# A change to a kernel

A Trainium2 kernel in raw Bass. Each change is traced through the code before it is run; then its result is given, and at the end why.

## The inputs

From the reference program:

~~~python
D_MODEL = 1024
BATCH = 1
SEQ = 512
DEPTH = 2
ATT_HEADS = 8
ATT_KV_GROUPS = 2
ATT_HPG = ATT_HEADS // ATT_KV_GROUPS
HEAD_DIM = 64
D_ATT = ATT_HEADS * HEAD_DIM
D_KV = ATT_KV_GROUPS * HEAD_DIM
N_BRANCH = 3
CMP_LEN = 32
CMP_STRIDE = 16
CMP_HIDDEN = 256
SLC_BLOCK = 64
SLC_TOPN = 16
WINDOW = 512
Q_BLOCK = 128
SEL_FORCE = 1.0e4
REL_BUCKETS = 32
REL_MAX_DIST = 128
GMLP_GROUPS = 4
GMLP_GROUP_DIM = 64
D_GMLP = GMLP_GROUPS * GMLP_GROUP_DIM
GMLP_CHUNK = 128
SSM_HEADS = 4
SSM_HEAD_DIM = 64
D_SSM = SSM_HEADS * SSM_HEAD_DIM
SSM_GROUPS = 2
SSM_STATE = 128
SSM_CONV = 4
SSM_CHUNK = 256
D_XBC = D_SSM + 2 * SSM_GROUPS * SSM_STATE
D_MIX = D_ATT + D_GMLP + D_SSM
D_ATT_IN = D_ATT + 6 * D_KV + ATT_HEADS * N_BRANCH
D_GMLP_IN = 2 * D_GMLP
D_SSM_IN = D_SSM + D_XBC + SSM_HEADS
D_IN = D_ATT_IN + D_GMLP_IN + D_SSM_IN
D_FF = 2816
N_SUB = 3
ALPHA = (2 * DEPTH) ** 0.25
BETA = (8 * DEPTH) ** -0.25
LN_EPS = 1e-5
_first_inputs = first_inputs
D_MIX_2 = D_MODEL
def setup_inputs(seed=0):
    out = dict(first_inputs(seed))
    for name, value in second_inputs(seed + 1).items():
        if name != "x":
            out[name + "_2"] = value
    return out
def setup_inputs(seed=0):
    import zlib
    import numpy as np
    out = dict(_drawn_inputs(seed))
    spreads = {}
    factors = {'dn_norm_g_2': 5.558, 'sc_norm_g_2': 3.063, 'norm2_g_2': 2.956, 'final_norm_g_2': 2.863}
    for name, (base, spread) in spreads.items():
        noise = np.random.default_rng([zlib.crc32(name.encode()), seed]).standard_normal(out[name].shape)
        drawn = base * np.exp(spread * noise) if base else spread * noise
        out[name] = __import__('jax').numpy.asarray(drawn.astype(out[name].dtype))
    for name, factor in factors.items():
        out[name] = (out[name] * factor).astype(out[name].dtype)
    return out
~~~

## The kernel

This version passes the check below. Parts that the changes do not touch are left out, as marked.

~~~python
import math
from collections import namedtuple
from contextlib import ExitStack, contextmanager
import numpy as np
import concourse.bass as bass
from concourse import mybir
F32 = mybir.dt.float32
F32R = mybir.dt.float32r
ALU = mybir.AluOpType
ACT = mybir.ActivationFunctionType
AX = mybir.AxisListType
P = 128
T = 512
TT = T // P
D = 1024
DT = D // P
F = 2816
FT = F // P
DEPTH = 2
ALPHA = (2 * DEPTH) ** 0.25
LN_EPS = 1e-5
RMS_EPS = 1e-6
HEADS, GROUPS, HD = 8, 2, 64
HPG = HEADS // GROUPS
KV = GROUPS * HD
N_BRANCH = 3
CMP_LEN, CMP_STRIDE, CMP_HID = 32, 16, 256
N_CMP = (T - CMP_LEN) // CMP_STRIDE + 1
BUCKETS, MAX_DIST = 32, 128
Q_OFF = 0
KC_OFF = HEADS * HD
VW_OFF = KC_OFF + 5 * KV
GATE_OFF = KC_OFF + 6 * KV
GMLP_OFF = GATE_OFF + HEADS * N_BRANCH
D_GMLP, GG, GGD = 256, 4, 64
Z_OFF = GMLP_OFF + 2 * D_GMLP
D_SSM, SH, SG, NSTATE, SCONV = 256, 4, 2, 128, 4
XBC_OFF = Z_OFF + D_SSM
D_XBC = D_SSM + 2 * SG * NSTATE
XT = D_XBC // P
DT_OFF = XBC_OFF + D_XBC
D_IN = DT_OFF + SH
MASKED = -1.0e30
FLOOR = -1.0e29
DH, DHD, DCONV = 4, 128, 4
DW = DH * DHD
SCW, SCCONV = 512, 3
SCT = SCW // P
W2_COLS = 4 * DW + 2 * DH + 3 * SCW
LEVELS = 7
def rel_bucket_onehot():
    dist = T - 1 - np.arange(T + P)
    n = np.maximum(dist, 0)
    exact = BUCKETS // 2
    nf = np.maximum(n, 1).astype(np.float32)
    large = exact + (np.log(nf / exact) / math.log(MAX_DIST / exact) * (BUCKETS - exact)).astype(np.int32)
    bucket = np.where(n < exact, n, np.minimum(large, BUCKETS - 1))
    out = np.zeros((BUCKETS + 1, T + P), np.float32)
    seen = dist >= 0
    out[bucket[seen], np.nonzero(seen)[0]] = 1
    out[BUCKETS, ~seen] = 1
    return np.roll(out, 1 - P, axis=1)
def triangle():
    return (np.arange(T + P * 3)[None, :] - P * 3 >= np.arange(P)[:, None]).astype(np.float32)
def level_masks():
    i = np.arange(P)
    out = np.zeros((P, LEVELS, P), np.float32)
    for n in range(LEVELS):
        m = 1 << n
        out[:, n, :] = ((i[:, None] // (2 * m) == i[None, :] // (2 * m))
                        & ((i // m) % 2 == 0)[:, None] & ((i // m) % 2 == 1)[None, :])
    return out
class Memory:
    pass
class Ahead:
# ... lines 76 to 89 stand in the diff
    return lambda name, *shape: memory.enter_context(nc.sbuf_tensor(prefix + name, [P, *shape], F32))
PITCH = 256
def rounded(nc, memory, prefix):
    return lambda name, *shape: memory.enter_context(nc.sbuf_tensor(prefix + name, [P, *shape], F32R, align_bytes=PITCH))
def product(pe, out, stationary, moving, first, last):
    (sh, sl), (mh, ml) = stationary, moving
    pe.matmul(out, sh, mh, start=first, stop=False, skip_group_check=True)
    pe.matmul(out, sh, ml, start=False, stop=False, skip_group_check=True)
    return pe.matmul(out, sl, mh, start=False, stop=last, skip_group_check=True)
def low_part(dve, low, value, high):
    return dve.tensor_tensor(low, value, high.bitcast(F32), ALU.subtract)
def chain(engine, sem):
    done = [0]
    def link(instruction):
        done[0] += 1
        instruction.then_inc(sem, 1)
        engine.wait_ge(sem, done[0])
        return instruction
    return link
def setup(nc, M, I, ahead, hid):
    order = [2, 0, 3, 1]
    with stage(nc, "setup", "consts tri_landed onehot x_landed rel_landed mask_row turned copied tape_ready tape_copied "
               "c_landed c_ready vectors_landed vectors_turned vectors_copied "
               "ada0 ada1 ada2 ada3 ada4 ada5 ada6 ada7 ada_mac ada_partial ada_column mod_chain mod_ready h_value h_high h_ready") as (block, S), ExitStack() as memory:
        sb = tensors(nc, memory, "s_")
        onehot, relx, vectors = sb("onehot", T + P), sb("relx", HEADS), sb("vectors", DEPTH, P)
        flat = hid[:].rearrange("p f n -> p (f n)")
        tape = flat[:, KEPT * T:KEPT * T + HEADS * (T + P)].rearrange("p (h n) -> p h n", h=HEADS)
        ada, part = sb("ada_chunks", 4, DT, T), sb("ada_part", 2, T)
        xT, h, mod = hid[:, 0:DT, :], sb("h", 4, T), sb("mod", 2 * DT)
        ada_landed = [S.ada0, S.ada1, S.ada2, S.ada3, S.ada4, S.ada5, S.ada6, S.ada7]
        @block.sync
        def _(sp):
            with nc.allow_non_contiguous_dma(reason="one vector as columns"):
                sp.dma_start(M.ccol[:], I.c[0].rearrange("(k p) -> p k", p=P)).then_inc(S.c_landed, 16)
            sp.dma_start(M.ident[:], const(nc, np.eye(P), "c_ident")).then_inc(S.consts, 16)
            sp.dma_start(M.ones[:], const(nc, np.ones((P, P)), "c_ones")).then_inc(S.consts, 16)
            for i in range(TT):
                sp.dma_start(M.xr[:, i, :], I.x[0, i * P:(i + 1) * P, :]).then_inc(S.x_landed, 16)
            for l in range(DEPTH):
                sp.dma_start(vectors[0:72, l, :], I.ada_b[l].rearrange("(r n) -> r n", n=P)).then_inc(S.vectors_landed, 16)
                sp.dma_start(vectors[72:96, l, :], I.ln_g[l].rearrange("s (d n) -> (s d) n", n=P)).then_inc(S.vectors_landed, 16)
                sp.dma_start(vectors[96:120, l, :], I.ln_b[l].rearrange("s (d n) -> (s d) n", n=P)).then_inc(S.vectors_landed, 16)
            sp.dma_start(onehot[0:BUCKETS + 1, :], const(nc, rel_bucket_onehot(), "c_bucket")).then_inc(S.onehot, 16)
            sp.dma_start(relx[0:BUCKETS, :], I.rel_bias).then_inc(S.rel_landed, 16)
            sp.dma_start(M.tri[:], const(nc, triangle(), "c_tri")).then_inc(S.tri_landed, 16)
            sp.wait_ge(S.ada_partial, 2)
            ahead.load(sp)
            sp.wait_ge(S.tape_copied, 2 * HEADS)
            sp.dma_start(M.tape_dram.rearrange("h p n -> p h n"), tape).then_inc(M.tape_stored, 16)
            sp.wait_ge(S.tri_landed, 16)
        @block.gpsimd
        def _(pool):
            for n, c in enumerate(order):
                for k in (0, 4):
                    pool.dma_start(ada[:, n, k:k + 4], I.ada_w[0].rearrange("(k p) n -> p k n", p=P)[:, k:k + 4, T * c:T * (c + 1)]
                                   ).then_inc(ada_landed[2 * n + k // 4], 16)
        @block.tensor
        def _(pe):
            pe.wait_ge(S.consts, 32)
            pe.wait_ge(S.x_landed, 16 * TT)
            for d in range(DT):
                if d >= 4:
                    pe.wait_ge(S.copied, d - 3)
                for i in range(TT):
                    mm = pe.transpose(M.ps[:, d % 4, i * P:(i + 1) * P], M.xr[:, i, d * P:(d + 1) * P], M.ident[:])
                mm.then_inc(S.turned, 1)
            pe.wait_ge(S.vectors_landed, 16 * 3 * DEPTH)
            for l in range(DEPTH):
                mm = pe.transpose(M.ps[:, 6, P * l:P * l + 120], vectors[0:120, l, :], M.ident[0:120, 0:120])
            mm.then_inc(S.vectors_turned, 1)
            def ada_column(n):
                c = order[n]
                pe.wait_ge(S.ada_partial, n + 1)
                for q in range(T // P):
                    mm = pe.matmul(M.ps[:, 7, 4 * c + q:4 * c + q + 1], part[:, n % 2, q * P:(q + 1) * P], M.ones[:, 0:1], start=True, stop=True)
                mm.then_inc(S.ada_column, 1)
            def tape_rows(h):
                row = relx[0:BUCKETS + 1, h:h + 1].to_broadcast([BUCKETS + 1, P])
                if h >= 2:
# ... lines 170 to 261 left out
        self.M, self.I, self.pieces = M, I, len(columns) * (DT // ADA_K)
# ... lines 263 to 338 left out
        self.nc, self.M, self.I, self.boundary = nc, M, I, boundary
# ... lines 340 to 349 left out
        M, I, b = self.M, self.I, self.boundary
# ... lines 351 to 550 left out
        self.M, self.I, self.layer, self.sub = M, I, layer, sub
# ... lines 552 to 565 left out
    for which, w in enumerate((w_gate, w_up)):
# ... lines 567 to 570 left out
def ffn(nc, M, I, tag, w_gate, w_up, w_down, boundary, mine, ahead=None, ada=None, residual=None, hid=None):
# ... lines 572 to 574 left out
    with ExitStack() as memory, stage(nc, tag, signals, mine) as (block, S):
# ... lines 576 to 589 left out
        landed = mine.landed
        view = lambda w, s: w[:, s].rearrange("p (w k n) -> p w k n", w=2, k=DT)
        @block.sync
        def _(sp):
# ... lines 594 to 606 left out
            if ahead is not None:
                sp.wait_ge(S.wide_split, FT - 1)
                ahead.load(sp)
# ... lines 610 to 751 left out
class Chunks:
    WIDTH = 256
    def __init__(self, nc, memory, tag, M, pieces, landed, counted=0):
        self.counted = counted
        self.M, self.pieces, self.landed = M, pieces, landed
# ... lines 757 to 760 left out
    def load_all(self, sp, S, first, ahead):
# ... lines 762 to 767 left out
        if ahead is not None:
            sp.wait_ge(S.w_split, len(self.pieces) - 1)
            ahead.load(sp)
# ... lines 771 to 790 left out
def project(nc, M, I, tag, chunks, tiles, others=(), mine=None, ahead=None, dve_steps=None, act_steps=None, residual=None, pe_steps=None,
# ... lines 792 to 798 left out
    with ExitStack() as memory, stage(nc, tag, signals, mine) as (block, S):
# ... lines 800 to 803 left out
        def _(sp):
            W.load_all(sp, S, 2, ahead)
# ... lines 806 to 911 left out
def mixer1_project(nc, M, A, I, l, mine, ahead, residual):
# ... lines 913 to 923 left out
    project(nc, M, I, f"proj1_{l}", mixer1_part(I.w_in[l], EARLY), mixer1_tiles(A, EARLY), others=others, mine=mine, ahead=ahead,
# ... lines 925 to 945 left out
def mixer1_attend(nc, M, A, I, l, mine, ahead):
# ... lines 947 to 955 left out
    signals = ("scores biased shifted probs turned first_copied second_copied pv mixed norm_chain product act_evacuated dve_evacuated "
               "cleared conv_chain convolved dt_chain dt_size dt_exp dt_plus dt_ln" + SPLIT_SIGNALS)
    with ExitStack() as memory, stage(nc, f"attn_{l}", signals, mine) as (block, S):
# ... lines 959 to 970 left out
        def _(sp):
# ... lines 972 to 975 left out
            ahead.load(sp)
# ... lines 977 to 1086 left out
        def _(dve):
# ... lines 1088 to 1128 left out
            def convolve(c):
                dve.wait_ge(S.dve_evacuated, evacuated(c))
                dve.wait_ge(S.cleared, 2)
# ... lines 1132 to 1154 left out
            dve.memset(A.raw[:, :, 0:SCONV - 1], 0.0).then_inc(S.cleared, 1)
            dve.memset(A.blk[:, :, :, :, N_CMP:], 0.0).then_inc(S.cleared, 1)
# ... lines 1157 to 1186 left out
def mixer1_rest(nc, M, A, I, l, mine, ahead):
# ... lines 1188 to 1191 left out
    with ExitStack() as memory, stage(
# ... lines 1193 to 1203 left out
        landed = mine.landed
# ... lines 1205 to 1208 left out
        def _(sp):
# ... lines 1210 to 1213 left out
            ahead.load(sp)
# ... lines 1215 to 1560 left out
def mix_out(nc, M, I, tag, mixes, turned, w_out, boundary, mine, ahead):
# ... lines 1562 to 1564 left out
    with ExitStack() as memory, stage(nc, tag, signals, mine) as (block, S):
# ... lines 1566 to 1574 left out
        def _(sp):
# ... lines 1576 to 1578 left out
            if ahead is not None:
                sp.wait_ge(S.rows_split, down.n)
                ahead.load(sp)
# ... lines 1582 to 1634 left out
def mixer1(nc, M, I, l, mine, ahead):
    with ExitStack() as outer:
# ... lines 1637 to 1665 left out
        mix_out(nc, M, I, f"out1_{l}", [A.mix, A.mix_local], None, I.w_out[l], Boundary("ln", l, 1), rows_ahead, ahead)
# ... lines 1667 to 1672 left out
def mixer2_project(nc, M, A, I, l, mine, ahead):
# ... lines 1674 to 1769 left out
    project(nc, M, I, f"proj2_{l}", mixer2_chunks(I.w_in_2[l]), tiles, others=others, mine=mine, ahead=ahead,
# ... lines 1771 to 1780 left out
def mixer2_delta(nc, M, A, I, l, mine, ahead):
# ... lines 1782 to 1784 left out
    with ExitStack() as memory, stage(nc, f"delta_{l}", "sums chain gains gain_exp g_rows diff decay rows_exp q_scaled kk qk "
# ... lines 1786 to 1790 left out
        landed = mine.landed
# ... lines 1792 to 1810 left out
        def _(sp):
# ... lines 1812 to 1815 left out
            ahead.load(sp)
# ... lines 1817 to 2062 left out
                n, i = u // TT, u % TT
                b = first_bank(u)
                if n == 0:
                    dve.wait_ge(S.t1, u + 1)
                    dve.tensor_tensor(heads(X[:, i]), eye, heads(M.ps[:, b]), ALU.subtract).then_inc(S.xy_ready, 1)
                else:
                    dve.wait_ge(S.xy_ready, u - TT + 1)
                    dve.wait_ge(S.x_up, u - TT + 1)
                    if n < LEVELS - 1:
                        dve.tensor_tensor(X[:, i], X[:, i], M.ps[:, b + 1], ALU.subtract)
                    dve.tensor_tensor(Y[:, i], Y[:, i], M.ps[:, b], ALU.subtract).then_inc(S.xy_ready, 1)
            mask(0)
            mask(1)
            evacuate(TT - 1)
            for u in range(UNITS):
                if u + 2 < UNITS:
                    mask(u + 2)
                update(u)
                if u >= 3 and u % 2 and 4 + (u - 3) // 2 < len(sequence):
                    evacuate(4 + (u - 3) // 2)
            for i in range(TT):
                dve.wait_ge(S.u_ready, i + 1)
                dve.tensor_copy(A.u[:, i], M.ps[:, first_bank(UNITS + i)]).then_inc(S.u_copied, 1)
            def output(i):
                dve.wait_ge(S.o, i + 1)
                dve.tensor_copy(A.mix[:, i, :], M.ps[:, 1 + i % 2]).then_inc(S.o_copied, 1)
            state, vn = heads(A.state[:]), A.v_new[:]
            for i in range(TT):
                if i:
                    dve.wait_ge(S.ws, i)
                    dve.tensor_tensor(vn, A.u[:, i], M.ps[:, 0], ALU.subtract).then_inc(S.v_new, 1)
                if i < TT - 1:
                    dve.wait_ge(S.s_add, i + 1)
                    if i:
                        dve.wait_ge(S.o, i + 1)
                        dve.wait_ge(S.s_ready, i)
                        link(dve.tensor_tensor(state, state, cols(A.gain[:, 32:48], i), ALU.mult))
                        dve.tensor_tensor(A.state[:], A.state[:], M.ps[:, 3], ALU.add).then_inc(S.s_ready, 1)
                    else:
                        dve.tensor_copy(A.state[:], M.ps[:, 3]).then_inc(S.s_ready, 1)
                output(i)
            dve.wait_ge(S.o_copied, TT)
            o = A.mix[:].rearrange("p i (h d) -> p (i h) d", h=DH)
            sq = A.BT[:].rearrange("p i (h d) -> p (i h) d", h=DH)
            link(dve.tensor_tensor(sq, o, o, ALU.mult))
            link(dve.tensor_reduce(A.root[:], sq, AX.X, ALU.add))
            dve.tensor_scalar(A.root[:], A.root[:], 1.0 / DHD, RMS_EPS, ALU.mult, ALU.add).then_inc(S.root_in, 1)
            link(dve.tensor_tensor(o, o, A.silz[:].rearrange("p i (h d) -> p (i h) d", h=DH), ALU.mult))
            link(dve.tensor_tensor(o, o, A.norm_g[:].unsqueeze(1).to_broadcast([P, TT * DH, DHD]), ALU.mult))
            dve.wait_ge(S.root_ready, 1)
            link(dve.reciprocal(A.root[:], A.root[:]))
            link(dve.tensor_tensor(o, o, A.root[:].unsqueeze(2).to_broadcast([P, TT * DH, DHD]), ALU.mult))
def mixer2(nc, M, I, l, mine, ahead):
    with ExitStack() as outer:
        A = Memory()
        A.layer = l
        sb = tensors(nc, outer, f"b{l}_")
        A.mix, A.scT = sb("mix", TT, DW), sb("scT", SCT, T)
        rows_ahead = out_ahead(nc, M, f"out2_{l}", I.w_out_2[l])
        with ExitStack() as memory:
            sb = tensors(nc, memory, f"b{l}_")
            A.qkv, A.silz = sb("qkv", 3 * DH, T), sb("silz", TT, DW)
            A.g, A.beta, A.norm_g = sb("g", TT, DH), sb("beta", TT, DH), sb("norm_g", DHD)
            A.sc_w, A.sc_g, A.eps = sb("sc_w", SCCONV, SCT), sb("sc_g", SCT), sb("eps", 2)
            delta_ahead = gated_ahead(nc, M, f"delta_{l}", I.w_in_2[l])
            with ExitStack() as inner:
                sb = tensors(nc, inner, f"b{l}_")
                A.raw, A.ba, A.conv_w = sb("raw", 3 * DH, T + DCONV - 1), sb("ba", TT, 2 * DH), sb("conv_w", DCONV, 3 * DH)
                A.dt_bias, A.a_log, A.a_neg = sb("dt_bias", DH), sb("a_log", DH), sb("a_neg", DH)
                A.dt_e, A.dt_u, A.dt_r, A.dt_ln = (sb(f"dt_{x}", TT, DH) for x in "eurl")
                A.sq, A.inverse = sb("sq", 4, T), sb("inverse", 4, T)
                mixer2_project(nc, M, A, I, l, mine, delta_ahead)
            with ExitStack() as inner:
                sb = tensors(nc, inner, f"b{l}_")
                A.D, A.LT = sb("D", TT, DW), sb("LT", TT, DW)
                A.qk, A.kdec, A.kbg, A.vb = sb("qk", TT, DW), sb("kdec", TT, DW), sb("kbg", TT, DW), sb("vb", TT, DW)
                A.rows, A.state, A.v_new = sb("rows", DW), sb("state", DW), sb("v_new", DW)
                A.G, A.gain, A.bg, A.root = sb("G", 16), sb("gain", 48), sb("bg", 16), sb("root", 16)
                A.prod, A.gate_c, A.sq, A.sc_root = sb("prod", 2, T + SCCONV - 1), sb("gate_c", 2, T), sb("sc_sq", T), sb("sc_root", T)
                A.BT, A.u, A.wT = A.D, A.D, A.LT
# ... lines 2143 to 2148 stand in the diff
        M.xr = sb("xr", TT, D)
        M.h_high, M.h_low = sr("h_high", DT, T), sr("h_low", DT, T)
        M.ident, M.tri, M.ones = sb("ident", P), sb("tri", T + 3 * P), sb("ones", P)
        M.raw = sb("raw", 2, 2 * D)
        M.stat, M.nmean, M.rstd = sb("stat", 16), sb("nmean", TT), sb("rstd", 2 * TT)
        M.ps = memory.enter_context(nc.psum_tensor("m_ps", [P, 8, T], F32))
        wide = lambda tag, l, n: ffn_ahead(nc, M, f"{tag}_{l}", I.ffn_w1[l, n], I.ffn_w3[l, n])
        wide2 = lambda l: ffn_ahead(nc, M, f"ffn3_{l}", I.ffn_w_gate_2[l], I.ffn_w_up_2[l])
        with ExitStack() as inner:
            sb = tensors(nc, inner, "m_")
            M.ccol, M.columns, M.mod, M.mod_rows = sb("ccol", DT), sb("columns", DEPTH, 120), sb("mod", 72), sb("mod_rows", P)
            M.tape_dram = nc.dram_tensor("bias_tape", [HEADS, P, T + P], F32, kind="Internal").ap()
            M.bias_dram = bass.AP(tensor=M.tape_dram.tensor, offset=0, ap=[[T + P - 1, P], [P * (T + P), HEADS], [1, T]])
            M.mod_dram = nc.dram_tensor("modulation", [DEPTH, 3, 3, D], F32, kind="Internal").ap()
            ffn_first = wide("ffn0", 0, 0)
            M.tape_stored = nc.alloc_semaphore("tape_stored")
            ffn_first.landed.append(M.tape_stored)
            first_memory = ExitStack()
            hid = tensors(nc, first_memory, "m_")("hid", FT, T)
            setup(nc, M, I, ffn_first, hid)
            for l in range(DEPTH):
                first = l == 0
                columns = [(l, c) for c in range(4 if first else 6, 16)]
                finished = ([("gate", 0, 0)] if first else []) + [("shift", l, 1), ("gate", l, 1), ("shift", l, 2)]
                project_ahead = chunks_ahead(nc, M, f"proj1_{l}", mixer1_part(I.w_in[l], EARLY))
                ffn(nc, M, I, f"ffn0_{l}", I.ffn_w1[l, 0], I.ffn_w3[l, 0], I.ffn_w2[l, 0], Boundary("ln", l, 0),
                    ffn_first, project_ahead, ada=Ada(M, I, columns, finished), residual=None if first else (l - 1, 2),
                    hid=hid if first else None)
                if first:
                    first_memory.close()
                ffn_second = wide("ffn2", l, 1)
                mixer1(nc, M, I, l, project_ahead, ffn_second)
                if first:
                    after = ffn_first = wide("ffn0", 1, 0)
                    boundary = Boundary("ln", l, 2)
                    ada = Ada(M, I, [(0, 16), (0, 17)] + [(1, c) for c in range(6)],
                              [("gate", 0, 2), ("shift", 1, 0), ("gate", 1, 0)])
                else:
                    after = chunks_ahead(nc, M, "proj2_0", mixer2_chunks(I.w_in_2[0]))
                    boundary = Boundary("ln_rms", l, 2, I.norm1_g_2[0])
                    ada = Ada(M, I, [(1, 16), (1, 17)], [("gate", 1, 2)])
                ffn(nc, M, I, f"ffn2_{l}", I.ffn_w1[l, 1], I.ffn_w3[l, 1], I.ffn_w2[l, 1], boundary, ffn_second, after,
                    ada=ada, residual=(l, 1))
        sb = tensors(nc, memory, "m_")
        M.levels, M.mask_neg = sb("levels", LEVELS, P), sb("mask_neg", P)
        for l in range(DEPTH):
            last = l == DEPTH - 1
            ffn_last = wide2(l)
            mixer2(nc, M, I, l, after, ffn_last)
            if last:
                after, boundary = None, Boundary("final", gain=I.final_norm_g_2, out=out)
            else:
                after = chunks_ahead(nc, M, f"proj2_{l + 1}", mixer2_chunks(I.w_in_2[l + 1]))
                boundary = Boundary("rms", gain=I.norm1_g_2[l + 1])
            ffn(nc, M, I, f"ffn3_{l}", I.ffn_w_gate_2[l], I.ffn_w_up_2[l], I.ffn_w_down_2[l], boundary, ffn_last, after)
_NAMES = ["x", "c", "rel_bias", "ada_w", "ada_b", "ln_g", "ln_b", "ffn_w1", "ffn_w3", "ffn_w2", "w_in", "w_out",
          "cmp_pe", "cmp_w1", "cmp_b1", "cmp_w2", "gmlp_ln_g", "gmlp_ln_b", "gmlp_ws", "gmlp_bs", "ssm_conv_w",
          "ssm_conv_b", "ssm_dt_bias", "ssm_a_log", "ssm_d", "ssm_norm_g", "norm1_g_2", "w_in_2", "dn_conv_w_2",
          "dn_a_log_2", "dn_dt_bias_2", "dn_norm_g_2", "sc_conv_w_2", "sc_norm_g_2", "w_out_2", "norm2_g_2",
          "ffn_w_gate_2", "ffn_w_up_2", "ffn_w_down_2", "final_norm_g_2"]
def kernel(**inputs):
    import concourse.bacc as bacc
    from concourse.bass_utils import run_bass_kernel_spmd
    nc = bacc.Bacc("TRN2", target_bir_lowering=False, num_devices=1)
    arrays, aps = {}, {}
    for name in _NAMES:
        a = np.ascontiguousarray(inputs[name])
        arrays[f"in_{name}"] = a
        aps[name] = nc.dram_tensor(f"in_{name}", a.shape, mybir.dt.from_np(a.dtype), kind="ExternalInput").ap()
    out = nc.dram_tensor("out", (1, T, D), F32, kind="ExternalOutput").ap()
    program(nc, namedtuple("Inputs", _NAMES)(**aps), out)
    return run_bass_kernel_spmd(nc, [arrays], core_ids=[0]).results[0]["out"]
~~~

## The check

Each version is built for the chip and then run in the instruction-level simulator with its race detector on. The run must end, and the outputs must be finite and agree with the reference within bounds. A version can fail by a data race, a semaphore race, a deadlock, NaN or inf, wrong values, a read of memory that it has not written, or a refusal by the build. The simulator fills memory that was never written with NaN and refuses most reads of bytes that still belong to an earlier tile.

## Change 1, to the kernel above

~~~diff
--- before.py
+++ after.py
@@ -76,14 +76,19 @@
     def __init__(self, nc, tag, load, slots=2):
         self.landed = [nc.alloc_semaphore(f"{tag}_ahead{s}") for s in range(slots)]
         self.load = lambda sp: load(sp, self.landed)
+HELD = []
 @contextmanager
 def stage(nc, name, signals, ahead=None):
     names = signals.split()
     sems = [nc.alloc_semaphore(f"{name}_{s}") for s in names]
     with nc.Block(name) as block:
         yield block, namedtuple("Signals", names)(*sems)
-    nc.clear_and_free_semaphores(sems + (ahead.landed if ahead else []))
-    nc.all_engine_barrier()
+    cleared = sems + (ahead.landed if ahead else [])
+    nc.clear_and_free_semaphores(cleared)
+    held = [nc.alloc_semaphore(f"{name}_held{sem.num}", num=sem.num) for sem in cleared]
+    for sem in HELD:
+        nc.release_semaphore(sem)
+    HELD[:] = held
 def const(nc, value, name):
     return nc.inline_tensor(np.ascontiguousarray(value, np.float32), name=name).ap()
 def tensors(nc, memory, prefix):
@@ -2143,6 +2148,7 @@
                 mixer2_delta(nc, M, A, I, l, delta_ahead, rows_ahead)
         mix_out(nc, M, I, f"out2_{l}", [A.mix], A.scT, I.w_out_2[l], Boundary("rms", gain=I.norm2_g_2[l]), rows_ahead, ahead)
 def program(nc, I, out):
+    HELD.clear()
     with ExitStack() as memory:
         sb, sr = tensors(nc, memory, "m_"), rounded(nc, memory, "m_")
         M = Memory()
~~~

### Trace

1. Hunks.
   - `HELD = []` is a new module list.
   - `stage` still calls `nc.clear_and_free_semaphores` on `sems` plus `ahead.landed`, but `nc.all_engine_barrier()` after it is gone.
   - The same numbers are re-allocated at once with `num=sem.num`. The previous stage's `HELD` entries are released and the new ones stored.
   - `program` begins with `HELD.clear()`. No buffer, bank, shape or tile index changes.

2. What did the removed barrier order? In the old text the clear of stage N's numbers came before it, and stage N+1, free to take those numbers, came after it. Without it, an engine may enter N+1 while the clear is pending. A reused number could then lose an increment or satisfy an old wait, so the allocator must be traced.

3. First trip, setup. Its signal string gives 31 names, and `ahead` is None. At exit 31 numbers are cleared, freed and taken again as `setup_held<num>`. `HELD` was empty, so nothing is released. `ffn0_0` and `project_ahead`, allocated next, cannot receive any of the 31. A late clear of setup numbers meets no increment or wait of `ffn0_0`.

4. Second trip, `ffn0_0`. At its exit its own numbers and `mine.landed` are cleared and held, including `M.tape_stored`, appended by `ffn_first.landed.append(M.tape_stored)`. Only then are setup's 31 released. Their clear was issued before the `ffn0_0` block. The issuing engine must pass through that block and its end before users of the released numbers begin. The reuse distance is two stages, with one full block between.

5. Does the block end really join the engines? The body of `nc.Block` is not printed. The preceding text put the clear directly after the `with nc.Block(name)` body with nothing else between, and the clear follows waits by five engines, so the join before the clear belongs to the block exit or to the clear call. The diff alters neither. Whichever of them joins the engines, stage N+1's join stands after clear N and before the release takes effect in N+2.

6. Middle trip, an early allocation: can an `Ahead` escape the two-stage distance? `ffn_second = wide("ffn2", l, 1)` is allocated after `ffn0_l` ends. Free numbers then include those of the stage before `ffn0_l`, whose clear precedes the join at the end of `ffn0_l`; the numbers of `ffn0_l` are held. `delta_ahead` and `rows_ahead` in `mixer2` are allocated between stages and follow the same rule. The first increments on them come in a later block. Closed by `held = [...]`, which takes the just-cleared numbers back before any other allocation.

7. Is an in-flight `Ahead` cleared too early? `ahead.load(sp)` in stage N increments the next stage's `landed`, whereas `stage` receives `mine` and clears `mine.landed` only. The passed list is as before.

8. Data across stages. Does N+1 read memory written in N that only the removed barrier covered? Example: the last instruction of the delta stage writes `A.mix`, through `link`, which is `then_inc` followed by `engine.wait_ge`, so DVE has waited for it before leaving. The next stage reads `A.mix` on other engines after the block join of step 5. Setup's store of the tape increments `M.tape_stored`, outside any stage barrier. The clear writes no tensor, so the second barrier separated no further data accesses from the first join. The ends of other engines' programs are largely left out.

9. Python-side checks. Names: `f"{name}_held{sem.num}"` has a distinct stage name (`ffn0_0`, `attn_1`, `delta_0`) and distinct numbers within a stage. A held handle is a fresh object, released once, since `HELD[:] = held` replaces the list. `HELD.clear()` prevents a second build from releasing handles of an old `nc`. Acceptance of `num=` and `release_semaphore` is builder behaviour not printed.

10. Does the count of semaphores fit? Live at once are the current stage, the previous stage's held set and a few `Ahead` sets of two to four. Setup has 31; attention lists 21 names plus `SPLIT_SIGNALS`. The delta and rest lists are partly left out, so the sum cannot be formed. The printed stages are near 30 each.

11. Last trip. After `ffn3_1` the clear runs with no barrier, and the final numbers stay held. No later block increments or waits on them, and the output work lies before that block's end.

12. Weighing. The riskiest place is a number re-used while its clear is pending. It is closed by re-allocation at once and release only at the next stage's exit, which leaves a whole joined block between clear and reuse. The remaining risk is the semaphore budget and the unseen builder calls. The forecast is that the version passes.

Verdict before the run: it passes the check (chance of passing: 83 in 100).

### Result

The version passed the check. It also gave the right result on a Trainium2 chip.

## Why change 1 passed

A near version failed with a semaphore race:

~~~text
SemaphoreRace: SP (I-384) waits for semaphore $111 ffn0_0_first_split >= 8 but is not ordered after Pool (I-380) (cleared it to 0), which can make it false again: on hardware the wait may pass before that, after it, or never.
~~~

From that version to this one:

~~~diff
--- before.py
+++ after.py
@@ -77,13 +77,17 @@
         self.landed = [nc.alloc_semaphore(f"{tag}_ahead{s}") for s in range(slots)]
         self.load = lambda sp: load(sp, self.landed)
+HELD = []
 @contextmanager
 def stage(nc, name, signals, ahead=None):
     names = signals.split()
-    waiting = len(nc.free_semaphores)
     sems = [nc.alloc_semaphore(f"{name}_{s}") for s in names]
-    assert waiting > 3 * len(names), (waiting, len(names))
     with nc.Block(name) as block:
         yield block, namedtuple("Signals", names)(*sems)
-    nc.clear_and_free_semaphores(sems + (ahead.landed if ahead else []))
+    cleared = sems + (ahead.landed if ahead else [])
+    nc.clear_and_free_semaphores(cleared)
+    held = [nc.alloc_semaphore(f"{name}_held{sem.num}", num=sem.num) for sem in cleared]
+    for sem in HELD:
+        nc.release_semaphore(sem)
+    HELD[:] = held
 def const(nc, value, name):
     return nc.inline_tensor(np.ascontiguousarray(value, np.float32), name=name).ap()
@@ -2145,4 +2149,5 @@
         mix_out(nc, M, I, f"out2_{l}", [A.mix], A.scT, I.w_out_2[l], Boundary("rms", gain=I.norm2_g_2[l]), rows_ahead, ahead)
 def program(nc, I, out):
+    HELD.clear()
     with ExitStack() as memory:
         sb, sr = tensors(nc, memory, "m_"), rounded(nc, memory, "m_")
~~~

The easiest break is a semaphore number reused while its clear is pending, since `nc.all_engine_barrier()` no longer follows the clear. `nc.clear_and_free_semaphores(cleared)` frees the numbers, but `held = [nc.alloc_semaphore(..., num=sem.num) for sem in cleared]` takes the same ones back at once. Only afterwards are the previous `HELD` entries released. Setup's 31 numbers therefore stay out of `ffn0_0` and become free only after that stage's block, by which time Pool has been through the block that follows its clear.

The near version shows what this prevents. Its SP (I-384) waited on $111, `ffn0_0_first_split >= 8`, with no order after Pool (I-380), which cleared it to 0. Setup is the only stage before `ffn0_0`, so the cleared $111 was a setup number handed straight to `ffn0_0`. The near version's `assert waiting > 3 * len(names)` counted free numbers but did not choose which were handed out, so a just-cleared one could come next. The deciding rule is from the message: a wait on a reused number must be ordered after the earlier clear that can make it false again. That the block exit or the clear call joins the engines is inferred from the pass, which does not tell the two apart; neither body is printed.

The trace in hindsight. The forecast was right. Steps 3 and 4 decided it: `HELD` is empty at setup's exit, so nothing is released there, the 31 numbers are taken back, and they are released only after `ffn0_0`. The counts of 31 setup names and 21 attention names hold. Step 5 is the weak one: its "the clear follows waits by five engines" has no printed line behind it, and the message shows only that Pool does the clear. Steps 5, 9 and 10 rested on the unseen block exit, builder calls and signal lists. The result settles that the build accepts `num=` and `release_semaphore`, that the numbers suffice, and that no race is reported from the missing barrier.

To carry over. When a barrier after a semaphore clear is removed, check that each cleared number is kept from the next stage until a later join orders its users after the clear; a count of free numbers does not show which one is handed out.
